# A change to a kernel

A Trainium2 kernel in raw Bass. Each change is traced through the code before it is run; then its result is given, and at the end why.

## The inputs

From the reference program:

~~~python
D_MODEL = 1024
BATCH = 1
SEQ = 512
DEPTH = 2
N_MIXERS = 2
N_A = (DEPTH + N_MIXERS - 1) // N_MIXERS
N_B = DEPTH // N_MIXERS
RWKV_HEAD = 64
RWKV_HEADS = D_MODEL // RWKV_HEAD
D_DECAY_LORA = max(32, int(round(1.8 * D_MODEL ** 0.5 / 32)) * 32)
D_AAA_LORA = max(32, int(round(1.8 * D_MODEL ** 0.5 / 32)) * 32)
D_MV_LORA = max(32, int(round(1.3 * D_MODEL ** 0.5 / 32)) * 32)
D_GATE_LORA = max(32, int(round(0.6 * D_MODEL ** 0.8 / 32)) * 32)
GN_EPS = RWKV_HEAD * 1e-5
ATT_HEADS = 16
ATT_HEAD_DIM = D_MODEL // ATT_HEADS
KV_LATENT = 128
IDX_HEADS = 8
IDX_DIM = 64
TOPK_MAX = 256
TOPK_DIV = 4
Q_BLOCK = 128
DSA_PROJ = ATT_HEADS * ATT_HEAD_DIM + KV_LATENT + IDX_HEADS * IDX_DIM + IDX_DIM + IDX_HEADS
REL_BUCKETS = 32
REL_MAX_DIST = 128
FFN_HIDDEN = -(-8 * D_MODEL // (3 * 256)) * 256
DEEPNORM_ALPHA = (2 * DEPTH) ** 0.25
DEEPNORM_BETA = (8 * DEPTH) ** -0.25
LN_EPS = 1e-5
DEPTH_2 = 1
D_CONV = D_MODEL // 2
CONV_WIDTH = 31
M_INNER = D_MODEL // 2
def setup_inputs(seed=0):
    out = dict(first_inputs(seed))
    for name, value in second_inputs(seed + 1).items():
        if name != "x":
            out[name + "_2"] = value
    return out
def setup_inputs(seed=0):
    import zlib
    import numpy as np
    out = dict(_drawn_inputs(seed))
    spreads = {}
    factors = {'rwkv_w1': 8.0,
     'rwkv_w2': 8.0,
     'rwkv_a1': 4.34,
     'rwkv_a2': 4.394,
     'rwkv_k_k': 8.0,
     'rwkv_k_a': 5.073,
     'rwkv_lnx_g': 8.0,
     'rwkv_lnx_b': 7.549,
     'dsa_kv_norm': 8.0,
     'b_ada_2': 3.035,
     'g_norm1_2': 8.0,
     'conv_dw_b_2': 8.0,
     'conv_ln_g_2': 8.0,
     'conv_ln_b_2': 8.0,
     'qk_conv_b_2': 8.0,
     'm_norm_g_2': 8.0,
     'g_norm2_2': 4.995,
     'b_rg_2': 8.0,
     'b_re_2': 7.502,
     'g_final_2': 2.756}
    for name, (base, spread) in spreads.items():
        noise = np.random.default_rng([zlib.crc32(name.encode()), seed]).standard_normal(out[name].shape)
        drawn = base * np.exp(spread * noise) if base else spread * noise
        out[name] = __import__('jax').numpy.asarray(drawn.astype(out[name].dtype))
    for name, factor in factors.items():
        out[name] = (out[name] * factor).astype(out[name].dtype)
    return out
~~~

## The kernel

This version passes the check below. Parts that the changes do not touch are left out, as marked.

~~~python
import math
from contextlib import ExitStack
import concourse.bass as bass
import numpy as np
from concourse import mybir
from concourse.alu_op_type import AluOpType as ALU
F32 = mybir.dt.float32
I32 = mybir.dt.int32
U32 = mybir.dt.uint32
F32R = mybir.dt.float32r
ACT = mybir.ActivationFunctionType
AX = mybir.AxisListType
P = 128
D = 1024
T = 512
KD = D // P
NT = T // P
HALF = 512
# ... lines 19 to 60 left out
    def sem(self, name):
        sem = self.nc.alloc_semaphore(f"{self.phase}_{name}")
        self.sems.append(sem)
        return sem
# ... lines 65 to 73 left out
def spread(row, n=P):
    return row.rearrange("(a d) -> a d", a=1).broadcast_to([n, row.shape[0]])
# ... lines 76 to 84 left out
def swiglu(nc, phase, stay, z_loaded, mod, w_in, w_out, ln_g, ln_b, x_out, x_stored, next_cond, next_w, next_b, next_mod, norm=None, squares=None, ahead=None):
# ... lines 86 to 93 left out
    x, ident, sc, sh = (stay[n] for n in ("x", "ident", "sc", "sh"))
    with ExitStack() as ctx:
        room = Room(nc, ctx, phase)
# ... lines 97 to 120 left out
        cond = room.sb("cond", [P, KD])
        sig = room.sb("sig", [P, KD])
        room.gap(160)
        ones = room.sb("ones", [P, P], F32R)
# ... lines 125 to 129 left out
        bank = [room.ps(f"bank{i}", [P, HALF]) for i in range(8)]
        names = """v_loaded affine_loaded gt_loaded xT_psum xT_done xT_split hidden sil_done act_done down_used
                   y_psum steps root var_done normed wi_highs wi_split wo_gated wo_highs wo_split act_steps
                   cond_loaded sig_done cond_done nsteps nsum_done n_psum nrow_done nbias_zero first_high first_split nsum_high squared eps_done"""
# ... lines 134 to 139 left out
        row = lambda v: v.rearrange("(a n) -> a n", a=1)
# ... lines 141 to 146 left out
        with nc.Block() as block:
            @block.sync
            def _(sp):
                def load_piece(p, b):
                    cols = bass.ds(p * PIECE, PIECE)
                    sp.dma_start(nw[:, b, :, :], next_w_v[:, :, cols]).then_inc(nw_loaded[b], 16)
                    sp.dma_start(nbias[0:1, b, :], row(next_b)[:, cols]).then_inc(nw_loaded[b], 16)
# ... lines 154 to 200 left out
            def _(pool):
                pool.dma_start(cond[:, :], by_lane(next_cond)).then_inc(s["cond_loaded"], 16)
# ... lines 203 to 214 left out
            def _(pe):
                for k in range(KD):
                    for t in range(NT):
                        last = nc.tensor.transpose(bank[k][:, t * P:(t + 1) * P], x[:, t, k:D:KD], ident[:, :])
                    last.then_inc(s["xT_psum"], 1)
                pe.wait_ge(s["xT_done"], 2)
                pe.wait_ge(s["cond_done"], 1)
                def next_sum(p, b):
                    pe.wait_ge(s["nsum_done"], p + 2)
                    pe.wait_ge(s["nrow_done"], p + 1)
                    nc.tensor.matmul(bank[4 + b][:, 0:PIECE], ones[:, :], nsum_high[:, b, :], start=True, stop=False)
                    nc.tensor.matmul(bank[4 + b][:, 0:PIECE], ones[:, :], nsum_low[:, b, :], start=False, stop=True).then_inc(s["n_psum"], 1)
# ... lines 227 to 286 left out
            def _(act):
                def next_row(p, b):
# ... lines 289 to 292 left out
                    act.dma_start(row(next_mod)[:, bass.ds(p * PIECE, PIECE)], nrow[:, b, :]).then_inc(nstored[b], 16)
# ... lines 294 to 299 left out
                for k in range(KD):
                    act.wait_ge(s["xT_psum"], k + 1)
                    nc.scalar.activation(xT[:, k, :], bank[k][:, :], ACT.Identity, bias=sh[:, k:k + 1],
                                         scale=sc[:, k:k + 1]).then_inc(s["xT_done"], 1)
                act.wait_ge(s["cond_loaded"], 16)
                nc.scalar.activation(sig[:, :], cond[:, :], ACT.Sigmoid).then_inc(s["sig_done"], 1)
# ... lines 306 to 335 left out
                if squares is not None:
                    act.wait_ge(s["squared"], NT - 1)
                    act.wait_ge(s["eps_done"], 1)
                    nc.scalar.activation(squares[:, 0:NT - 1], squares[:, 0:NT - 1], ACT.Sqrt, scale=1.0 / D, bias=stay["eps"][:, :])
# ... lines 340 to 342 left out
            def _(dve):
# ... lines 344 to 350 left out
                nc.vector.tensor_scalar(ones[:, :], ident[:, :], 0.0, 1.0, ALU.mult, ALU.add).then_inc(s["cond_done"], 1)
# ... lines 352 to 372 left out
                def next_piece(p, b):
                    dve.wait_ge(nw_loaded[b], per_piece(p, 32, b))
                    total = nsum[:, b, :]
                    for k in range(KD):
                        if k > 1:
                            dve.wait_ge(s["nsteps"], p * SUMS + k - 1)
                        if k == 1:
                            ins = nc.vector.tensor_scalar(nsum_odd[:, :], nw[:, b, k, :], cond[:, k:k + 1], None, ALU.mult)
                        else:
                            out = nsum_odd[:, :] if k % 2 else total
                            ins = nc.vector.scalar_tensor_tensor(out=out, in0=nw[:, b, k, :], scalar=cond[:, k:k + 1],
# ... lines 384 to 401 left out
                link(nc.vector.tensor_tensor(cond[:, :], cond[:, :], sig[:, :], ALU.mult))
# ... lines 403 to 462 left out
HEADS = 16
# ... lines 464 to 470 left out
HALF_P = P // 2
def rwkv_project(nc, room, buf, stay, x_in, cond_in, ada_w, ada_b, w, ident_dram, head_rows_dram, masks_dram):
    AR, BT, KT, V, G, PC, BON, cond = (buf[n] for n in ("AR", "BT", "KT", "V", "G", "PC", "BON", "cond"))
    V_low, G_high = buf["V_low"], buf["G_high"]
    xs_own, own_low, ident = stay["xs"], stay["h_high"], stay["ident"]
    xx = room.sb("xx", [P, KD, T])
    raw, low = zip(*(room.shared((f"raw{i}", [P, KD, QUARTER], F32), (f"low{i}", [P, KD, QUARTER], F32R)) for i in range(3)))
    high = [room.sb(f"high{i}", [P, KD, QUARTER], F32R) for i in range(2)]
# ... lines 479 to 490 stand in the diff
    mu = room.sb("mu", [P, 6, KD])
    vec_rows = room.sb("vec_rows", [5 * KD, P])
    vec = room.sb("vec", [P, 6, KD])
    head_of = room.sb("head_of", [P, KD, SUM_ROWS // 2])
    nrm, inv_low, bonus = room.shared(("nrm", [SUM_ROWS, T], F32), ("inv_low", [SUM_ROWS, T], F32R), ("bonus", [SUM_ROWS, T], F32))
# ... lines 496 to 508 left out
    a1 = wide[2][:, o1:o2].rearrange("p (k n) -> p k n", k=KD)
    w2 = wide[2][0:R_W, o2:o2 + D]
    a2 = wide[2][HALF_P:HALF_P + R_A, o2:o2 + D]
    g1 = wide[0][:, 0:KD * R_G].rearrange("p (k n) -> p k n", k=KD)
    g2a = wide[1][:, 0:D]
# ... lines 514 to 527 stand in the diff
    selector_loaded = room.sem("selector_loaded")
    selector_done = room.sem("selector_done")
    ring_loaded = [room.sem(f"ring_loaded{i}") for i in range(3)]
    weight_high = room.sem("weight_high")
    weight_split = room.sem("weight_split")
    consts = room.sem("consts")
    vec_psum = room.sem("vec_psum")
    vec_done = room.sem("vec_done")
    xT_psum = room.sem("xT_psum")
# ... lines 537 to 563 left out
    jobs += [(n, q) for n in ("R", "K") for q in range(KD)] + [("V", j) for j in range(4 * NT)]
# ... lines 565 to 571 left out
    def last_job(n):
        return ("R", 2 * n + 1) if n < 4 else ("K", 2 * (n - 4) + 1) if n < 8 else ("V", 4 * (n - 8) + 3)
    def quarter_loaded(n):
        return ring_loaded[n % 3], 16 * (n // 3 + 1) + (64 if n % 3 == 2 else 0)
    with nc.Block() as block:
        @block.sync
        def _(sp):
# ... lines 579 to 588 stand in the diff
                sp.dma_start(raw[n % 3][:, :, :], lane(w["rkv"][m])[:, :, c * QUARTER:(c + 1) * QUARTER]).then_inc(ring_loaded[n % 3], 16)
            for dst, src in ((w1, lane(w["w1"])), (a1, lane(w["a1"])), (w2, w["w2"]), (a2, w["a2"])):
                sp.dma_start(dst, src).then_inc(ring_loaded[2], 16)
            load_quarter(0)
            load_quarter(1)
# ... lines 594 to 604 left out
        def _(pool):
            for n in range(2):
                pool.dma_start(bias[:, n, :], by_lane(ada_b[n * D:(n + 1) * D])).then_inc(bias_loaded, 16)
            for n, name in enumerate(("w0", "a0", "k_k", "k_a", "r_k")):
                pool.dma_start(vec_rows[n * KD:(n + 1) * KD, :], w[name].rearrange("(q p) -> q p", p=P)).then_inc(rows_loaded, 16)
            for m in range(6):
                pool.dma_start(mu[:, m, :], by_lane(w["mu"][m])).then_inc(v_loaded, 16)
            pool.dma_start(head_rows_raw, head_rows_dram).then_inc(selector_loaded, 16)
            pool.wait_ge(h_done, KD)
# ... lines 614 to 636 stand in the diff
                    who, count = taker[n - 4]
                    pe.wait_ge(act_took if who == "act" else dve_took, count)
            def pair_sums(into, q):
                for odd in range(2):
                    n = q + odd
                    rows = slice(odd * SUM_ROWS // 2, (odd + 1) * SUM_ROWS // 2)
                    last = nc.tensor.matmul(into[rows, :], head_of[:, n, :], sq[:, odd, :], start=(q == 0), stop=(q == KD - 2), skip_group_check=True)
# ... lines 644 to 660 left out
            for n, (name, q) in enumerate(jobs):
                bank_free(n)
                out = bank[n % 4]
                if name in ("Hw", "Ha"):
                    s, weight, R = (0, w1, R_W) if name == "Hw" else (1, a1, R_A)
                    rows = out[0:R, :] if name == "Hw" else out[HALF_P:HALF_P + R, :]
# ... lines 667 to 670 left out
                elif name in ("Z", "A"):
                    pe.wait_ge(act_took, 1 if name == "Z" else 2)
                    weight, x = (w2, hid[0:R_W, 0, :]) if name == "Z" else (a2, hid[HALF_P:HALF_P + R_A, 0, :])
# ... lines 674 to 686 left out
                elif name == "V":
# ... lines 688 to 694 left out
                elif name == "Hg":
                    pe.wait_ge(ring_loaded[0], 16 * 5)
                    rows = P if q == 0 else R_G2
                    for k in range(KD):
                        pe.wait_ge(xs_done, KD * 5 + k + 1)
                        last = nc.tensor.matmul(out[0:rows, :], g1[:, k, q * P:q * P + rows], xx[:, k, :],
# ... lines 701 to 709 left out
                if (name, q) == ("V", 0):
                    norm_sums(KD - 2)
                if name == "V" and 7 <= q < 7 + KD:
                    spread_inverse(q - 7)
                if name == "V" and q >= 4 * NT - KD and q % 2:
# ... lines 715 to 718 left out
                    pe.wait_ge(bonus_done, 1)
                    for t in range(NT):
                        last = nc.tensor.transpose(bank[7][:, t * SUM_ROWS:(t + 1) * SUM_ROWS], bonus[:, t * P:(t + 1) * P], ident[0:SUM_ROWS, 0:SUM_ROWS])
                    last.then_inc(bonus_psum, 1)
        @block.scalar
# ... lines 724 to 729 stand in the diff
                nc.scalar.activation(hT[:, k, 1:T + 1], bank[k][:, :], ACT.Identity, bias=sh[:, k:k + 1],
                                     scale=sc[:, k:k + 1]).then_inc(h_done, 1)
            def arrived(name, q):
                n = number[(name, q)]
                act.wait_ge(job_done, n + 1)
                return bank[n % 4]
# ... lines 736 to 752 left out
            act.wait_ge(vec_done, 2)
            nc.scalar.activation(hid[0:R_W, 0, :], arrived("Hw", 0)[0:R_W, :], ACT.Tanh).then_inc(act_took, 1)
            nc.scalar.copy(hid[HALF_P:HALF_P + R_A, 0, :], arrived("Ha", 0)[HALF_P:HALF_P + R_A, :]).then_inc(act_took, 1)
            for q in range(KD):
                nc.scalar.activation(BT[:, q, :], arrived("Z", q)[:, :], ACT.Sigmoid, bias=vec[:, W0, q:q + 1]).then_inc(act_took, 1)
                nc.scalar.activation(AR[:, q, 0, :], arrived("A", q)[:, :], ACT.Sigmoid, bias=vec[:, A0, q:q + 1]).then_inc(act_took, 1)
# ... lines 759 to 763 left out
            for q in range(KD):
# ... lines 765 to 768 left out
                nc.scalar.activation(KT[:, q, :], AR[:, q, 0, :], ACT.Identity, bias=vec[:, KA1, q:q + 1], scale=vec[:, KA, q:q + 1]).then_inc(exps_done, 1)
# ... lines 770 to 796 left out
            def value(j):
                c, t = divmod(j, NT)
                nc.scalar.copy(V[:, t, c * QUARTER:(c + 1) * QUARTER], arrived("V", j)[:, 0:QUARTER]).then_inc(act_took, 1)
# ... lines 800 to 819 left out
        def _(dve):
            link = chain(dve, steps)
            link(nc.vector.memset(resets[:, :], 1.0))
            nc.vector.memset(resets[:, 0:T:CHUNK], 0.0).then_inc(consts, 1)
            link(nc.vector.memset(head_of[:, :, :], 0.0))
            for q in range(KD):
                link(nc.vector.memset(head_of[0:HD, q, 2 * q:2 * q + 1], 1.0))
                last = nc.vector.memset(head_of[HD:P, q, 2 * q + 1:2 * q + 2], 1.0)
# ... lines 828 to 853 stand in the diff
            dve.wait_ge(v_loaded, 16 * 6)
            def mix_one(into, m, k):
                nc.vector.scalar_tensor_tensor(out=into[:, k, :], in0=xx[:, k, :], scalar=mu[:, m, k:k + 1],
                                               in1=hT[:, k, 1:T + 1], op0=ALU.mult, op1=ALU.add).then_inc(xs_done, 1)
            def quarter_low(n):
                dve.wait_ge(weight_high, n + 1)
                low_half(nc.vector, flat(low[n % 3]), flat(raw[n % 3]), flat(high[n % 2])).then_inc(weight_split, 1)
# ... lines 861 to 864 left out
            for k in range(KD):
                dve.wait_ge(h_done, k + 1)
                link(nc.vector.tensor_tensor(xx[:, k, :], hT[:, k, 0:T], hT[:, k, 1:T + 1], ALU.subtract))
# ... lines 868 to 907 left out
            def key(q):
# ... lines 909 to 912 left out
                nc.vector.tensor_scalar(kk[:, s, :], bank[n % 4][:, :], vec[:, KK, q:q + 1], None, ALU.mult).then_inc(kk_done, 1)
# ... lines 914 to 937 left out
            def bonus_part(q):
                if q >= 2:
                    dve.wait_ge(rk_used, q // 2 * 2)
                nc.vector.scalar_tensor_tensor(out=sq[:, q % 2, :], in0=AR[:, q, 1, :], scalar=vec[:, RK, q:q + 1], in1=KT[:, q, :],
# ... lines 942 to 944 left out
            for q in range(KD):
# ... lines 946 to 948 left out
                mix_one(xx, 5, q)
# ... lines 950 to 953 left out
def rwkv_buffers(room):
    return {
# ... lines 956 to 958 left out
        **dict(zip(("V_low", "V"), room.shared(("V_low", [P, KD, T], F32R), ("V", [P, NT, D], F32)))),
# ... lines 960 to 981 left out
def rwkv_chunks(nc, room, buf, Y, acc, stay, ada_w, ada_b):
    AR, BT, KT, V, PC, cond = (buf[n] for n in ("AR", "BT", "KT", "V", "PC", "cond"))
    HQ = KD // 2
    ada = room.sb("ada", [P, 2, 2 * D])
# ... lines 986 to 990 left out
    ident = stay["ident"]
# ... lines 992 to 1010 left out
    ada_loaded = [room.sem(f"ada_loaded{i}") for i in range(2)]
# ... lines 1012 to 1028 left out
    with nc.Block() as block:
        @block.sync
        def _(sp):
            for n in range(2 * KD):
# ... lines 1033 to 1035 left out
                sp.dma_start(ada[:, h, :], ada_w.rearrange("(p k) n -> p k n", k=KD)[:, k, 2 * D * (h + 1):2 * D * (h + 2)]).then_inc(ada_loaded[h], 16)
        @block.gpsimd
        def _(pool):
            nc.gpsimd.memset(S[:, 0, :, :], 0.0).then_inc(s["s_zeroed"], 1)
            nc.gpsimd.memset(acc[:, :], 0.0).then_inc(s["acc_zeroed"], 1)
            pool.wait_ge(s["acc_zeroed"], 1)
            pool.dma_start(acc[0:1, :], ada_b.rearrange("(a n) -> a n", a=1)[:, 2 * D:6 * D]).then_inc(s["acc_biased"], 16)
        @block.tensor
        def _(pe):
            def matmul(out, lhs, rhs, start=True, stop=True):
                return nc.tensor.matmul(out, lhs, rhs, start=start, stop=stop, skip_group_check=True)
# ... lines 1047 to 1093 left out
            def added(a, first=False):
# ... lines 1095 to 1105 left out
            def values(t, e):
                for q in range(KD):
                    for cc in range(2):
                        last = matmul(pC[own[cc], e, q * CHUNK:(q + 1) * CHUNK], MK[own[cc], e, q, 0, :], V[own[cc], t, head(q, e)])
                last.then_inc(s["z_psum"], 1)
            def own_values(t, e):
                for q in range(KD):
                    for cc in range(2):
                        matmul(pC[own[cc], e, q * HD:(q + 1) * HD], MK[own[cc], e, q, 1, :], V[own[cc], t, head(q, e)], start=q == 0, stop=False)
            pe.wait_ge(buf["masks_loaded"], 16)
            for t in range(NT):
# ... lines 1117 to 1152 left out
                added(0, True)
                pe.wait_ge(s["w1_done"], 2 * t + 2)
                pe.wait_ge(s["x_done"], kept(t, 1, 0) + 1)
                added(1)
                for level in range(2, LEVELS):
# ... lines 1158 to 1166 left out
                    if level < LEVELS - 1:
                        pe.wait_ge(s["xt_done"], turn(t, level, 0) + 1)
                        added(0)
# ... lines 1170 to 1179 left out
                        added(1)
# ... lines 1181 to 1186 left out
                for q in range(KD):
                    for e in range(2):
                        for cc in range(2):
                            matmul(pD[own[e], cc, q * HD:(q + 1) * HD], Ktok[own[cc], head(q, e)], V[own[cc], t, head(q, e)], start=q == 0, stop=False)
# ... lines 1191 to 1221 left out
        def _(act):
# ... lines 1223 to 1234 left out
            def moments(t):
                act.wait_ge(s["mean_done"], t + 1)
                for h in range(HEADS):
                    if h >= SPARES:
                        act.wait_ge(s["square_done"], HEADS * t + h - SPARES + 1)
                    nc.scalar.activation(spare[:, h % SPARES, :], Y[:, t, h * HD:(h + 1) * HD], ACT.Square, bias=nmean[:, t, h:h + 1],
# ... lines 1241 to 1243 left out
                nc.scalar.activation(rstd[:, t, :], rstd[:, t, :], ACT.Sqrt, scale=1.0 / HD, bias=gn_eps[:, :]).then_inc(s["root_done"], 1)
            def normed(t, first=0, last=HEADS):
# ... lines 1246 to 1248 left out
                for h in range(first, last):
                    rows = Y[:, t, h * HD:(h + 1) * HD]
                    nc.scalar.activation(rows, rows, ACT.Identity, scale=rstd[:, t, h:h + 1], bias=nmean[:, t, h:h + 1]).then_inc(s["norm_done"], 1)
# ... lines 1252 to 1296 left out
        def _(dve):
# ... lines 1298 to 1303 left out
            def add_modulation(first, count):
                for i in range(first, first + count):
                    n, side = divmod(i, 2)
                    k, h = divmod(n, 2)
                    dve.wait_ge(ada_loaded[h], 16 * (k + 1))
# ... lines 1309 to 1312 left out
                    into = acc[:, 2 * D * h + side * HALF_ADD:2 * D * h + (side + 1) * HALF_ADD]
                    nc.vector.scalar_tensor_tensor(out=into, in0=ada[:, h, side * HALF_ADD:(side + 1) * HALF_ADD], scalar=cond[:, k:k + 1], in1=into,
# ... lines 1315 to 1320 left out
            def bonus(t):
                dve.wait_ge(s["k_psum"], 2 * t + 2)
                nc.vector.tensor_tensor(KT[:, :, t * P:(t + 1) * P].rearrange("p q (e i) -> p q e i", e=2),
                                        V[:, t, :].rearrange("p (q e i) -> p q e i", e=2, i=HD),
# ... lines 1325 to 1394 left out
def rwkv_finish(nc, room, buf, Y, acc, stay, next_w_in, z_loaded, x_in, mod, w, ln_g, ln_b):
# ... lines 1396 to 1399 left out
    G = buf["G"][:, :, :].rearrange("p t (a n) -> p (t a) n", n=T)
    mean, rvar = (buf[n][:, LAST, :] for n in ("nmean", "rstd"))
    x, ident, sc, sh = (stay[n] for n in ("x", "ident", "sc", "sh"))
# ... lines 1403 to 1410 left out
    ones = room.sb("ones", [P, P])
    row = room.sb("row", [1, 3 * D])
# ... lines 1413 to 1415 left out
    bank = [room.ps(f"bank{i}", [P, HALF]) for i in range(8)]
# ... lines 1417 to 1424 left out
    mod_psum = room.sem("mod_psum")
# ... lines 1426 to 1448 left out
    with nc.Block() as block:
        @block.sync
        def _(sp):
# ... lines 1452 to 1455 left out
            sp.dma_start(x_first, x_in.rearrange("(t p) d -> p t d", p=P)).then_inc(loaded, 16)
# ... lines 1457 to 1461 left out
        def _(pool):
            nc.gpsimd.memset(ones[:, :], 1.0).then_inc(ones_set, 1)
# ... lines 1464 to 1467 left out
        def _(pe):
# ... lines 1469 to 1483 left out
            for n in range(8):
# ... lines 1485 to 1489 left out
                nc.tensor.matmul(bank[(n + 1) % 4][0:lanes, :], ones[:, 0:lanes], acc[:, n * HALF:(n + 1) * HALF], start=True, stop=True).then_inc(mod_psum, 1)
# ... lines 1491 to 1508 left out
        def _(act):
            def take_mod(n):
                act.wait_ge(mod_psum, n + 1)
                if n < 2:
                    nc.scalar.activation(gt[:, n * HALF:(n + 1) * HALF], bank[(n + 1) % 4][:, :], ACT.Identity, bias=1.0).then_inc(mod_took, 1)
                else:
                    nc.scalar.copy(row[:, (n - 2) * HALF:(n - 1) * HALF], bank[(n + 1) % 4][0:1, :]).then_inc(mod_took, 1)
            def affine(t):
# ... lines 1517 to 1519 left out
                for n in range(KD):
                    nc.scalar.activation(z[:, t % 2, n, :], bank[4 + n // 4][:, (n % 4) * P:(n % 4 + 1) * P], ACT.Identity,
                                         scale=lnx[:, n:n + 1], bias=lnx[:, KD + n:KD + n + 1]).then_inc(z_done, 1)
# ... lines 1523 to 1537 left out
            affine(0)
# ... lines 1539 to 1548 left out
            act.dma_start(mod.rearrange("(a n) -> a n", a=1)[:, 3 * D:6 * D], row[:, :]).then_inc(row_stored, 16)
            affine(1)
# ... lines 1551 to 1554 left out
            affine(2)
            out_high(2)
            row_root(1)
            affine(3)
# ... lines 1559 to 1608 left out
def rwkv(nc, stay, next_w_in, z_loaded, x_in, cond_in, ada_w, ada_b, mod, w, ln_g, ln_b, ident_dram, masks_dram, head_rows_dram):
    with ExitStack() as ctx:
        buf = rwkv_buffers(Room(nc, ctx, "rwkv"))
        buf["cond"] = stay["cond"]
        with ExitStack() as inner:
            rwkv_project(nc, Room(nc, inner, "proj"), buf, stay, x_in, cond_in, ada_w, ada_b, w, ident_dram, head_rows_dram, masks_dram)
# ... lines 1615 to 1617 left out
        acc = stay["acc"]
        with ExitStack() as inner:
            rwkv_chunks(nc, Room(nc, inner, "chunks"), buf, Y, acc, stay, ada_w, ada_b)
        with ExitStack() as inner:
            rwkv_finish(nc, Room(nc, inner, "mixed"), buf, Y, acc, stay, next_w_in, z_loaded, x_in, mod, w, ln_g, ln_b)
# ... lines 1623 to 1642 left out
def dsa(nc, stay, next_w_in, z_loaded, x_in, x_stored, mod, w, ln_g, ln_b, buckets_dram, causal_dram, rows_dram, skew_dram):
    gate = mod[2 * D:3 * D]
    x, v, ident, sc, sh = (stay[n] for n in ("x", "v", "ident", "sc", "sh"))
# ... lines 1646 to 1652 left out
    with ExitStack() as ctx:
        room = Room(nc, ctx, "dsa")
        room.sems.append(x_stored)
        oT_high, hT = room.shared(("oT_high", [P, KD, T], F32R), ("hT", [P, KD, T], F32))
# ... lines 1657 to 1678 left out
        bias_r, bias = room.shared(("bias_r", [P, HEADS, T], F32R), ("bias", [P, HEADS, T], F32))
# ... lines 1680 to 1689 left out
        sums = room.sb("sums", [P, KD, 2 * NT])
# ... lines 1691 to 1703 left out
        bank = [room.ps(f"bank{i}", [P, HALF]) for i in range(8)]
        names = """v_loaded tail_loaded b_loaded u_loaded tok_loaded kidx_loaded xT_psum h_done job_done
# ... lines 1706 to 1720 left out
        GROUPS = [[(0, 2), (0, 0)], [(1, 2), (1, 0)], [(0, 3)], [(1, 3)], [(0, 1), (1, 1)]]
# ... lines 1722 to 1727 left out
        with nc.Block() as block:
            @block.sync
            def _(sp):
# ... lines 1731 to 1747 left out
                for t in range(NT):
                    sp.dma_start(x[:, t, :], x_in[t * P:(t + 1) * P, :]).then_inc(s["x_again_loaded"], 16)
                sp.wait_ge(s["normed"], NT)
            @block.gpsimd
            def _(pool):
# ... lines 1753 to 1763 left out
                for h in range(HEADS):
                    start = h * P * SKEW + P - 1
                    pool.dma_start(bias[:, h, :], skew_dram[start:start + P * (SKEW - 1)].rearrange("(p u) -> p u", p=P)[:, 0:T]).then_inc(s["bias_loaded"], 16)
# ... lines 1767 to 1773 left out
            def _(pe):
                for k in range(KD):
                    for t in range(NT):
                        last = nc.tensor.transpose(bank[k][:, t * P:(t + 1) * P], x[:, t, k:D:KD], ident[:, :])
                    last.then_inc(s["xT_psum"], 1)
# ... lines 1779 to 1782 left out
                def project(name, q):
# ... lines 1784 to 1786 left out
                    for k in range(KD):
                        if name == "tok":
                            pe.wait_ge(s["tok_loaded"], 32)
                            out, lhs, rhs = bank[n % 4][:, 0:LATENT + IDX_HEADS], hT[:, k, q * P:(q + 1) * P], w_tok[:, k, :]
# ... lines 1791 to 1799 left out
                        else:
                            slot = 1 - q // 4
                            pe.wait_ge(ring_loaded[slot], 16 if slot else 32)
                            out, lhs, rhs = bank[n % 4][:, :], ring(slot)[:, k, (q % 4) * P:(q % 4 + 1) * P], hT[:, k, :]
# ... lines 1804 to 1863 left out
                def logits(q):
# ... lines 1865 to 1867 left out
                    def masked(e, t):
                        nc.tensor.matmul(logits_at(e, t), ident_r[:, :], sel_r[:, OFF[t]:OFF[t] + NK[t]], start=True, stop=False,
                                         skip_group_check=True)
                    def scored(e, t):
                        rows = slice(HD * e, HD * (e + 1))
                        return nc.tensor.matmul(logits_at(e, t), qT[rows, q, t * P:(t + 1) * P], kT[rows, q, 0:NK[t]], start=False, stop=True,
                                                skip_group_check=True)
# ... lines 1875 to 1884 left out
                    nc.tensor.matmul(bank[4][:, :].rearrange("p (e n) -> p e n", e=2), ident_r[:, :],
                                     sel_r[:, OFF[1]:OFF[1] + NK[1]].rearrange("p (a n) -> p a n", a=1).broadcast_to([P, 2, NK[1]]),
                                     start=True, stop=False, skip_group_check=True)
# ... lines 1888 to 1906 left out
                def output(q, first):
# ... lines 1908 to 1912 left out
                    for ks in (0, 1) if first else (2, 3):
                        for e in range(2):
                            rows = slice(HD * e, HD * (e + 1))
                            last = nc.tensor.matmul(bank[5][rows, ks * P:T], v[:, ks, (2 * q + e) * HD:(2 * q + e + 1) * HD], p_blocks(q, e, ks),
                                                    start=(ks == 0), stop=(ks == NT - 1), skip_group_check=True)
# ... lines 1918 to 1947 left out
            def _(act):
                for k in range(KD):
                    act.wait_ge(s["xT_psum"], k + 1)
                    nc.scalar.activation(hT[:, k, :], bank[k][:, :], ACT.Identity, bias=sh[:, k:k + 1], scale=sc[:, k:k + 1]).then_inc(s["h_done"], 1)
# ... lines 1952 to 2003 left out
                def exponentials(q, group):
                    act.wait_ge(s["max_done"], 5 * q + group + 1)
                    for e, t in GROUPS[group]:
                        part = L[:, q % 2, e, OFF[t]:OFF[t] + NK[t]]
                        col = COLUMN[e, t]
                        ins = nc.scalar.activation(part, part, ACT.Exp, bias=nmax[:, q % 2, col:col + 1], accum_out=sums[:, q, col:col + 1])
# ... lines 2010 to 2051 left out
            def _(dve):
                link = chain(dve, s["steps"])
                nc.vector.tensor_copy(ident_r[:, :], ident[:, :]).then_inc(s["ident_done"], 1)
                for k in range(KD):
                    dve.wait_ge(s["h_done"], k + 1)
                    nc.vector.tensor_copy(h_high[:, k, :], hT[:, k, :]).then_inc(s["h_highs"], 1)
                    dve.wait_ge(s["h_highs"], k + 1)
                    low_half(nc.vector, h_low[:, k, :], hT[:, k, :], h_high[:, k, :]).then_inc(s["h_split"], 1)
# ... lines 2060 to 2101 left out
                def maxima(q, group):
# ... lines 2103 to 2105 left out
                    for e, t in GROUPS[group]:
                        col = COLUMN[e, t]
                        ins = link(nc.vector.tensor_tensor_reduce(L[:, q % 2, e, OFF[t]:OFF[t] + NK[t]], logits_at(e, t), bias[:, 2 * q + e, T - NK[t]:T],
# ... lines 2109 to 2179 left out
def hybrid(nc, stay, blocks_at, blocks_loaded, x_in, x_stored, mod, w, upto_dram, pick_dram):
    gate = mod[2 * D:3 * D]
    x, hT_high, ident, sc, sh = (stay[n] for n in ("x", "h_high", "ident", "sc", "sh"))
# ... lines 2183 to 2185 left out
    with ExitStack() as ctx:
        room = Room(nc, ctx, "hyb")
        room.sems.append(x_stored)
        hT, hT_low, w_out0 = room.shared(("hT", [P, KD, T], F32), ("hT_low", [P, KD, T], F32R), ("w_out0", [P, KD, HALF], F32))
# ... lines 2190 to 2227 left out
        ones = room.sb("ones", [P, P])
# ... lines 2229 to 2231 left out
        bank = [room.ps(f"bank{i}", [P, HALF]) for i in range(5)]
        num = room.ps("num", [P, 2, HALF])
        bank += [num[:, 0, :], num[:, 1, :], room.ps("bank7", [P, HALF])]
        names = """rows_loaded c_loaded v_loaded if_loaded wc_loaded wm_loaded wo_loaded last_squared root xn_done vec_psum vec_done xT_psum h_done
# ... lines 2236 to 2266 left out
        with nc.Block() as block:
            @block.sync
            def _(sp):
                for n, (_, c0, _) in enumerate(blocks):
                    if n == 1:
                        sp.wait_ge(s["if_zeroed"], 1)
                        for row, i0 in ((0, I0), (F_ROW, F0)):
                            sp.dma_start(w_if[:, :, row:row + M_HEADS], w_in[:, :, i0:i0 + M_HEADS]).then_inc(s["if_loaded"], 16)
# ... lines 2275 to 2291 left out
                for t in range(NT):
                    sp.dma_start(x[:, t, :], x_in[t * P:(t + 1) * P, :]).then_inc(s["x_again_loaded"], 16)
# ... lines 2294 to 2302 left out
            def _(pe):
                for k in range(KD):
# ... lines 2305 to 2308 left out
                    last.then_inc(s["xT_psum"], 1)
                pe.wait_ge(s["rows_loaded"], 16 * 6)
# ... lines 2311 to 2316 left out
                last.then_inc(s["vec_psum"], 1)
# ... lines 2318 to 2331 left out
                pe.wait_ge(s["vec_done"], 2)
# ... lines 2333 to 2457 left out
            def _(act):
                nc.scalar.activation(xn[:, NT - 1, :], x[:, NT - 1, :], ACT.Square, accum_out=ssq[:, NT - 1:NT]).then_inc(s["last_squared"], 1)
                act.wait_ge(s["last_squared"], 1)
                nc.scalar.activation(ssq[:, NT - 1:NT], ssq[:, NT - 1:NT], ACT.Sqrt, scale=1.0 / D, bias=eps[:, :]).then_inc(s["root"], 1)
                act.dma_start(pm[0:WIDTH, 0, 0:D_CONV], w["conv_dw_w"]).then_inc(s["rows_loaded"], 16)
                for n, name in enumerate(("conv_dw_b", "conv_ln_g", "conv_ln_b")):
                    act.dma_start(pm[WIDTH + n:WIDTH + n + 1, 0, 0:D_CONV], w[name].rearrange("(a n) -> a n", a=1)).then_inc(s["rows_loaded"], 16)
                act.dma_start(pm[0:QK_WIDTH, 1, 0:2 * M_INNER], w["qk_conv_w"]).then_inc(s["rows_loaded"], 16)
                act.dma_start(pm[QK_WIDTH:QK_WIDTH + 1, 1, 0:2 * M_INNER], w["qk_conv_b"].rearrange("(a n) -> a n", a=1)).then_inc(s["rows_loaded"], 16)
# ... lines 2467 to 2470 left out
                for k in range(KD):
                    act.wait_ge(s["xT_psum"], k + 1)
                    nc.scalar.activation(hT[:, k, :], bank[k][:, :], ACT.Identity, bias=sh[:, k:k + 1], scale=sc[:, k:k + 1]).then_inc(s["h_done"], 1)
                act.wait_ge(s["if_loaded"], 32)
                act.wait_ge(s["vec_psum"], 1)
                nc.scalar.copy(w_if_high[:, :, :], w_if[:, :, :]).then_inc(s["if_high"], 1)
                take_high(1)
                act.wait_ge(s["vec_done"], 2)
                act.wait_ge(s["if_psum"], 1)
                for n, row in enumerate((0, F_ROW)):
                    nc.scalar.activation(gates[:, n, :], bank[4][row:row + M_HEADS, :], ACT.Identity, bias=bif[:, n:n + 1]).then_inc(s["if_taken"], 1)
# ... lines 2482 to 2484 left out
                nc.scalar.activation(gates[:, 3, :], gates[:, 3, :], ACT.Ln, bias=1.0).then_inc(s["ln_done"], 1)
# ... lines 2486 to 2564 left out
            def _(dve):
# ... lines 2566 to 2580 left out
                for k in range(KD):
# ... lines 2582 to 2585 left out
                    low_half(nc.vector, hT_low[:, k, :], hT[:, k, :], hT_high[:, k, :]).then_inc(s["h_split"], 1)
# ... lines 2587 to 2589 left out
                dve.wait_ge(s["vec_psum"], 1)
                nc.vector.tensor_copy(vec1[:, :, :].rearrange("p q n -> p (q n)"), bank[2][:, 0:CQ * NV]).then_inc(s["vec_done"], 1)
                nc.vector.tensor_copy(vec2[:, :, :].rearrange("p q n -> p (q n)"), bank[2][:, CQ * NV:CQ * NV + KD * (QK_WIDTH + 1)]).then_inc(s["vec_done"], 1)
                low(1)
                dve.wait_ge(s["vec_done"], 2)
# ... lines 2595 to 2791 left out
GROUPS = 4
PER_GROUP = 8
EXPERTS = GROUPS * PER_GROUP
# ... lines 2795 to 2798 left out
UNITS = T * PICKS // P + EXPERTS + 2
# ... lines 2800 to 2810 left out
def descending():
    row = np.concatenate([8 - np.arange(PER_GROUP), 4 - np.arange(GROUPS), np.arange(P)])
    return np.repeat(row[None].astype(np.float32), P, axis=0)
def moe(nc, stay, mod, w, earlier_dram, numbers_dram, empty_dram, desc_dram, h_dram, table_dram, ys_dram, out):
    with ExitStack() as ctx:
# ... lines 2816 to 2824 left out
        rows_loaded = [keep.sem(f"{n}_rows_loaded") for n in ("gt", "gf")]
# ... lines 2826 to 2838 left out
def route(nc, room, stay, mod, w, earlier_dram, numbers_dram, empty_dram, desc_dram, h_dram, table_dram,
          weight, units, raw, low, loaded, w_views, xn, first_unit):
    shift, scale = mod[3 * D:4 * D], mod[4 * D:5 * D]
    x, ident = stay["x"], stay["ident"]
# ... lines 2843 to 2845 left out
    hT = room.sb("hT", [P, KD, T])
# ... lines 2847 to 2851 left out
    earlier = room.sb("earlier", [P, P])
    ones = room.sb("ones", [P, P])
# ... lines 2854 to 2876 left out
    before = room.sb("before", [1, UNITS, EXPERTS])
    u_exp = room.sb("u_exp", [1, 3, UNITS])
    bank = [room.ps(f"bank{i}", [P, HALF]) for i in range(8)]
# ... lines 2880 to 2892 left out
    with nc.Block() as block:
        @block.sync
        def _(sp):
            for n, row in enumerate((scale, w["g_norm"], shift)):
                sp.dma_start(lanes[:, n, :], by_lane(row)).then_inc(s["lanes_loaded"], 16)
# ... lines 2898 to 2922 left out
        def _(pe):
# ... lines 2924 to 2957 left out
            nc.tensor.matmul(bank[5][:, 0:NT * EXPERTS].rearrange("p (t e) -> p t e", e=EXPERTS), earlier[:, :], any_pick[:, :, :],
                             start=False, stop=True, skip_group_check=True).then_inc(s["rank_psum"], 1)
# ... lines 2960 to 2970 left out
        def _(act):
            nc.scalar.activation(h[:, late, :], x[:, late, :], ACT.Square, accum_out=ssq[:, late:late + 1]).then_inc(s["last_squared"], 1)
            act.wait_ge(s["last_squared"], 1)
            nc.scalar.activation(ssq[:, late:late + 1], ssq[:, late:late + 1], ACT.Sqrt, scale=1.0 / D, bias=eps[:, :]).then_inc(s["root"], 1)
            act.wait_ge(s["lanes_loaded"], 16 * 3)
            act.wait_ge(s["lanes_done"], 1)
            for k in range(KD):
                act.wait_ge(s["hT_psum"], k + 1)
                nc.scalar.activation(hT[:, k, :], bank[k][:, :], ACT.Identity, scale=lanes[:, 0, k:k + 1], bias=lanes[:, 2, k:k + 1]).then_inc(s["hT_done"], 1)
            act.wait_ge(s["b_loaded"], 16 * 2)
            act.wait_ge(s["lgT_psum"], 1)
            nc.scalar.activation(lgT[:, :], bank[0][0:ROUTES, :], ACT.Identity, bias=b_r[:, :]).then_inc(s["lgT_done"], 1)
# ... lines 2983 to 2999 left out
        def _(dve):
            link = chain(dve, s["steps"])
            tt, ts = nc.vector.tensor_tensor, nc.vector.tensor_scalar
            nc.vector.memset(ones[:, :], 1.0).then_inc(s["ones_done"], 1)
# ... lines 3004 to 3070 left out
            row = ends[0:1, :].rearrange("p (a e) -> p a e", a=1).broadcast_to([1, UNITS, EXPERTS])
# ... lines 3072 to 3089 left out
def experts(nc, room, raw, low, first_unit, loaded, w_views, stay, mod, w, h_dram, table_dram, ys_dram, units, rows_loaded):
# ... lines 3091 to 3098 left out
    ident = stay["ident"]
# ... lines 3100 to 3130 left out
    with nc.Block() as block:
        @block.sync
        def _(sp):
# ... lines 3134 to 3148 left out
            for h, row in enumerate((mod[5 * D:6 * D], w["g_final"])):
                sp.dma_start(xg[h][:, :], spread(row)).then_inc(rows_loaded[h], 16)
        @block.gpsimd
        def _(pool):
# ... lines 3153 to 3185 left out
            pool.wait_ge(s["rows_loaded"], 16)
# ... lines 3187 to 3232 left out
        def _(act):
# ... lines 3234 to 3264 left out
            act.dma_start(rows[:, :, :], table_dram.rearrange("(u p) c -> p u c", p=P)).then_inc(s["rows_loaded"], 16)
# ... lines 3266 to 3306 left out
def combine(nc, room, stay, ys_dram, weight, out, rows_loaded):
# ... lines 3308 to 3316 left out
    with nc.Block() as block:
# ... lines 3318 to 3327 left out
        def _(act):
# ... lines 3329 to 3331 left out
            def root(t):
                act.wait_ge(s["added"], t + 1)
# ... lines 3334 to 3336 left out
                nc.scalar.activation(ssq[:, t:t + 1], ssq[:, t:t + 1], ACT.Sqrt, scale=1.0 / D, bias=eps[:, :]).then_inc(s["root"], 1)
# ... lines 3338 to 3343 left out
        def _(dve):
            link = chain(dve, s["steps"])
            def mix(t):
# ... lines 3347 to 3351 left out
                nc.vector.tensor_tensor(x[:, t, :], x[:, t, :], y0, ALU.add).then_inc(s["added"], 1)
# ... lines 3353 to 3374 left out
        room = Room(nc, ctx, "stay")
# ... lines 3376 to 3382 left out
        stay.update(ident=room.sb("ident", [P, P]))
# ... lines 3384 to 3411 left out
    arrays.update(ident=np.eye(P, dtype=np.float32), masks=chunk_masks(), buckets=distance_buckets(), causal=causal_block(),
                  head_rows=head_rows(), upto=upto_block(), picks=head_picks(), earlier=earlier_block(), numbers=token_rows(), empty=empty_slots(), desc=descending())
# ... lines 3414 to 3420 left out
~~~

## The check

Each version is built for the chip and then run in the instruction-level simulator with its race detector on. The run must end, and the outputs must be finite and agree with the reference within bounds. A version can fail by a data race, a semaphore race, a deadlock, NaN or inf, wrong values, a read of memory that it has not written, or a refusal by the build. The simulator fills memory that was never written with NaN and refuses most reads of bytes that still belong to an earlier tile. The race detector takes semaphore waits and drains, with what follows from them, as order. Queue order serves between TensorE's matmuls and transposes, except in the row-tile case below; on another engine it does not order a compute instruction's write after an earlier compute instruction's read, whatever the distance. It also counts as data races, when nothing orders them, two engines on one PSUM bank and 32-partition quadrant, reads included; two matmuls from different row tiles of one tiling mode into one bank and quadrant; and two Pool instructions in which different Q7 cores both read or both write the same 16 partitions, the cores being counted from each operand's start partition. A wait on an engine's compute instruction covers its earlier compute instructions. Most reads of SBUF or PSUM bytes last written under another tensor's name are refused, padding included.

## Change 1, to the kernel above

~~~diff
--- before.py
+++ after.py
@@ -479,12 +479,12 @@
     hT = room.sb("hT", [P, KD, T + 1])
     G_xs = G[:, :, :].rearrange("p t (a n) -> p (t a) n", n=T)
     V_xs = V[:, :, :].rearrange("p t (a n) -> p (t a) n", n=T)
-    acc = xx[:, 0:KD // 2, :].rearrange("p k n -> p (k n)")
     ada = [v.rearrange("p (h n) -> p h n", n=2 * D)[:, h, :]
            for v, count in ((AR[:, :, :, :].rearrange("p q a t -> p (q a t)"), 4), (BT[:, :, :].rearrange("p q t -> p (q t)"), 2),
                             (KT[:, :, :].rearrange("p q t -> p (q t)"), 2)) for h in range(count)]
     sig = room.sb("sig", [P, KD])
     ones = room.sb("ones", [P, 1])
+    mod_sums = hT[:, 0, 0:HALF]
     bias = room.sb("bias", [P, 2, KD])
     affine = room.sb("affine", [P, 2, KD])
     sh, sc = affine[:, 0, :], affine[:, 1, :]
@@ -514,14 +514,15 @@
     g2b = wide[1][0:R_G2, D:2 * D]
     bank = [room.ps(f"bank{i}", [P, HALF]) for i in range(8)]
     ident_loaded = room.sem("ident_loaded")
-    x_loaded = room.sem("x_loaded")
+    x_loaded = [room.sem(f"x_loaded{t}") for t in range(NT)]
     v_loaded = room.sem("v_loaded")
     cond_loaded = room.sem("cond_loaded")
     ada_loaded = [room.sem(f"ada_loaded{k}") for k in range(KD)]
     bias_loaded = room.sem("bias_loaded")
     sig_done = room.sem("sig_done")
     cond_done = room.sem("cond_done")
-    added = room.sem("added")
+    mod_psum = room.sem("mod_psum")
+    mod_taken = room.sem("mod_taken")
     sums_psum = room.sem("sums_psum")
     sc_done = room.sem("sc_done")
     rows_loaded = room.sem("rows_loaded")
@@ -579,10 +580,9 @@
             sp.dma_start(cond[:, :], by_lane(cond_in)).then_inc(cond_loaded, 16)
             sp.dma_start(ident[:, :], ident_dram).then_inc(ident_loaded, 16)
             for k in range(KD):
-                if k == 4:
-                    for t in range(NT):
-                        sp.dma_start(V[:, t, :], x_in[t * P:(t + 1) * P, :]).then_inc(x_loaded, 16)
                 sp.dma_start(ada[k], ada_w.rearrange("(p k) n -> p k n", k=KD)[:, k, 0:2 * D]).then_inc(ada_loaded[k], 16)
+            for t in range(NT):
+                sp.dma_start(V[:, t, :], x_in[t * P:(t + 1) * P, :]).then_inc(x_loaded[t], 16)
             lane = lambda m: m.rearrange("(p k) n -> p k n", k=KD)
             def load_quarter(n):
                 m, c = divmod(n, 4)
@@ -614,23 +614,39 @@
             pool.dma_start(buf["masks"][:, :, :], masks_dram).then_inc(buf["masks_loaded"], 16)
         @block.tensor
         def _(pe):
-            pe.wait_ge(ident_loaded, 16)
-            pe.wait_ge(rows_loaded, 16 * 5)
-            nc.tensor.transpose(bank[7][:, 0:5 * KD], vec_rows[:, :], ident[0:5 * KD, 0:5 * KD]).then_inc(vec_psum, 1)
-            pe.wait_ge(x_loaded, 16 * NT)
+            pe.wait_ge(cond_done, 2)
             for k in range(KD):
-                if k == 7:
-                    pe.wait_ge(vec_done, 1)
-                    pe.wait_ge(added, KD)
+                pe.wait_ge(ada_loaded[k], 16)
+                for j in range(4):
+                    last = nc.tensor.matmul(bank[7][32 * j:32 * j + 1, :], cond[:, k:k + 1], ada[k][:, j * HALF:(j + 1) * HALF],
+                                            start=(k == 0), stop=(k == KD - 1), skip_group_check=True)
+                    if k == KD - 1:
+                        last.then_inc(mod_psum, 1)
+                if k == 3:
+                    pe.wait_ge(ident_loaded, 16)
+                    pe.wait_ge(rows_loaded, 16 * 5)
+                    nc.tensor.transpose(bank[6][:, 0:5 * KD], vec_rows[:, :], ident[0:5 * KD, 0:5 * KD]).then_inc(vec_psum, 1)
+            pe.wait_ge(vec_done, 1)
+            for t in range(NT):
+                pe.wait_ge(x_loaded[t], 16)
+                for k in range(KD - 1):
+                    last = nc.tensor.transpose(bank[k][:, t * P:(t + 1) * P], V[:, t, k:D:KD], ident[:, :])
+                    if t == NT - 1:
+                        last.then_inc(xT_psum, 1)
+                if t == 1:
+                    pe.wait_ge(mod_taken, 4)
                     for n in range(2):
                         for m in range(KD):
-                            last = nc.tensor.matmul(bank[7][:, n * KD + m:n * KD + m + 1], acc[:, n * D + m:(n + 1) * D:KD], ones[:, :],
-                                                    start=True, stop=True, skip_group_check=True)
-                    last.then_inc(sums_psum, 1)
-                    pe.wait_ge(sc_done, 1)
-                for t in range(NT):
-                    last = nc.tensor.transpose(bank[k][:, t * P:(t + 1) * P], V[:, t, k:D:KD], ident[:, :])
-                last.then_inc(xT_psum, 1)
+                            for e in range(2):
+                                row = 32 * (2 * n + e)
+                                last = nc.tensor.matmul(bank[7][e * HALF_P:(e + 1) * HALF_P, n * KD + m:n * KD + m + 1], mod_sums[row:row + 1, m:HALF:KD],
+                                                        ones[row:row + 1, :], start=True, stop=True, skip_group_check=True)
+                                if (n, m) == (1, KD - 1):
+                                    last.then_inc(sums_psum, 1)
+            pe.wait_ge(sc_done, 1)
+            for t in range(NT):
+                last = nc.tensor.transpose(bank[KD - 1][:, t * P:(t + 1) * P], V[:, t, KD - 1:D:KD], ident[:, :])
+            last.then_inc(xT_psum, 1)
             pe.wait_ge(h_done, KD)
             def bank_free(n):
                 if n >= 4:
@@ -724,6 +740,9 @@
         def _(act):
             act.wait_ge(cond_loaded, 16)
             nc.scalar.activation(sig[:, :], cond[:, :], ACT.Sigmoid).then_inc(sig_done, 1)
+            act.wait_ge(mod_psum, 4)
+            for j in (2, 3):
+                nc.scalar.copy(mod_sums[32 * j:32 * j + 1, :], bank[7][32 * j:32 * j + 1, :]).then_inc(mod_taken, 1)
             act.wait_ge(sc_done, 1)
             for k in range(KD):
                 act.wait_ge(xT_psum, k + 1)
@@ -828,26 +847,21 @@
                 if q < KD - 1:
                     link(last)
             last.then_inc(consts, 1)
-            nc.vector.memset(hT[:, :, 0:1], 0.0)
             nc.vector.memset(ones[:, :], 1.0).then_inc(cond_done, 1)
             dve.wait_ge(sig_done, 1)
             nc.vector.tensor_tensor(cond[:, :], cond[:, :], sig[:, :], ALU.mult).then_inc(cond_done, 1)
             dve.wait_ge(cond_done, 2)
             dve.wait_ge(vec_psum, 1)
-            nc.vector.tensor_copy(vec[:, 0:5, :].rearrange("p a q -> p (a q)"), bank[7][:, 0:5 * KD]).then_inc(vec_done, 1)
+            nc.vector.tensor_copy(vec[:, 0:5, :].rearrange("p a q -> p (a q)"), bank[6][:, 0:5 * KD]).then_inc(vec_done, 1)
             dve.wait_ge(vec_done, 1)
             nc.vector.tensor_scalar(vec[:, KA1, :], vec[:, KA, :], -1.0, 1.0, ALU.mult, ALU.add).then_inc(vec_done, 1)
             dve.wait_ge(bias_loaded, 32)
             link(nc.vector.tensor_scalar(bias[:, 1, :], bias[:, 1, :], 1.0, None, ALU.add))
-            for k in range(KD):
-                dve.wait_ge(ada_loaded[k], 16)
-                if k == 0:
-                    nc.vector.tensor_scalar(acc, ada[k], cond[:, k:k + 1], None, ALU.mult).then_inc(added, 1)
-                else:
-                    dve.wait_ge(added, k)
-                    nc.vector.scalar_tensor_tensor(out=acc, in0=ada[k], scalar=cond[:, k:k + 1], in1=acc,
-                                                   op0=ALU.mult, op1=ALU.add).then_inc(added, 1)
-            dve.wait_ge(sums_psum, 1)
+            dve.wait_ge(mod_psum, 4)
+            for j in range(2):
+                nc.vector.tensor_copy(mod_sums[32 * j:32 * j + 1, :], bank[7][32 * j:32 * j + 1, :]).then_inc(mod_taken, 1)
+            dve.wait_ge(sums_psum, 2)
+            nc.vector.memset(hT[:, :, 0:1], 0.0)
             nc.vector.tensor_tensor(affine[:, :, :].rearrange("p n k -> p (n k)"), bank[7][:, 0:2 * KD],
                                     bias[:, :, :].rearrange("p n k -> p (n k)"), ALU.add).then_inc(sc_done, 1)
             dve.wait_ge(vec_done, 2)
~~~

### Trace

1. The diff, hunk by hunk.
- Names: `acc` in `xx` goes. `mod_sums = hT[:, 0, 0:HALF]` comes in, 512 fp32 columns of existing space.
- Semaphores: `x_loaded` becomes four, one per token tile. `added` goes, and `mod_psum` and `mod_taken` are added.
- SP: the eight `ada` loads go first, then the four loads of `V`.
- TensorE: the modulation becomes 32 matmuls into bank 7, rows 0, 32, 64 and 96. The `vec` transpose moves to bank 6. The x transposes run t outermost for banks 0..6. Lane sums go into bank 7, and k = 7 is transposed last.
- ScalarE: copies of bank 7 rows 64 and 96 into `mod_sums`.
- VectorE: `vec` is taken from bank 6, rows 0 and 32 are copied, the memset of column 0 of `hT` moves behind `sums_psum`, and the eight accumulations go.

2. Loads. `ada[0..3]` lie in `AR`, `ada[4..5]` in `BT`, `ada[6..7]` in `KT`; x goes to `V`. No two of these views meet, so the new order of issue shares no bytes. Each `ada_loaded[k]` gets one increment of 16, met by `pe.wait_ge(ada_loaded[k], 16)`. Each `x_loaded[t]` also gets 16 once. One semaphore per in-flight load means no partial counts can mix.

3. Are the operands of the first matmuls ready? `pe.wait_ge(cond_done, 2)`: increment 1 is the memset of `ones`, increment 2 the product in `cond`. Both are VectorE instructions, so value 2 covers both. `cond[:, k:k + 1]` is [128, 1] and `ada[k][:, j * HALF:(j + 1) * HALF]` is [128, 512]; the output is [1, 512], one bank exactly.

4. Accumulation groups. At k = 0, j = 0..3 start groups at partitions 0, 32, 64 and 96 of bank 7; at k = 3 all add; at k = 7 all stop. Four groups are open in one bank. By the Trainium skill's PSUM page, a start clears the bank's bits only on the quadrants written, so j = 1 leaves quadrant 0 alone. All contract over 128 rows, hence one full row tile with four column tiles. Sums stay right and no row-tile conflict arises here.

5. Bank 6. At k = 3 the `vec_rows` transpose waits for identity and rows, then raises `vec_psum`. VectorE waits for that, copies, and raises `vec_done`. `pe.wait_ge(vec_done, 1)` stands before the x transposes that write bank 6, closing the read-then-write order.

6. Evacuation of bank 7. Only the k = 7 matmuls increment, so `mod_psum` reaches 4 after j = 3. ScalarE reads quadrants 2 and 3, VectorE quadrants 0 and 1. Could they collide when run together? Different quadrants of the bank do not conflict, and both engines write fp32 SBUF rows of their own. `mod_taken` reaches 2 + 2 = 4, which TensorE awaits before writing bank 7 again. The transposes of t = 0, 1 meanwhile touch banks 0..6 only.

7. Indexing of the lane sums. For n = 0, e = 0: row 0 holds columns 0..511. For n = 1, e = 1: row 96 holds 1536..2047. `m:HALF:KD` yields 64 elements, so output lane e * 64 + i gets column n * 1024 + e * 512 + m + 8i = n * 1024 + m + 8 * lane. That equals the old stride-8 slice. `ones[row:row + 1, :]` is set on all 128 partitions and starts on the same row. The values are as intended.

8. Row tiles of those same matmuls. Contraction is one partition, at start rows 0, 32, 64 and 96, so each lies in its own 32-row tile; the row position follows where `lhsT` and `rhs` start. Output is 64 partitions, column position 0 or 64. All 32 matmuls therefore have one tiling mode.
- n = 0, m = 0: e = 0 is row tile 0 into partitions 0..63; e = 1 is row tile 32 into 64..127. Disjoint quadrants.
- n = 0, m = 7: again row tile 0 into 0..63, column 7; row tile 32 into 64..127.
- n = 1, m = 0: e = 0 has `row = 64`, row tile 64, into partitions 0..63, column 8. e = 1 has row tile 96 into 64..127.
Within one n the halves never meet. Across n, row tiles 0 and 64 both write bank 7, quadrants 0 and 1, and row tiles 32 and 96 both write quadrants 2 and 3.

9. Does anything order n = 0 before n = 1? The loops hold no wait between them; `pe.wait_ge(mod_taken, 4)` is before both. The only increments are at `(n, m) == (1, KD - 1)`, after the crossing. Disjoint columns 0..7 and 8..15 do not help, since the conflict is by bank and quadrant. The Trainium skill's PSUM page says different row tiles may not access one bank at the same time and leaves the synchronisation to software; its TensorE page describes matmuls on different tiles overlapping within a few nanoseconds. In-order completion does not prevent overlapping writes. Queue order does not serve across row tiles in this check, so the pair is an unordered conflict.

10. Readers after it. `sums_psum` gets two increments, and VectorE waits for 2, then clears column 0 and adds. The last increment comes from e = 1, following e = 0. The memset cannot overtake the matmuls' reads of `mod_sums`. `sc_done` follows the memset, ScalarE waits for it before writing `hT[:, k, 1:T + 1]`, and the later `xx` subtraction waits for `h_done`, so column 0 is ordered too.

11. Progress. VectorE's wait on `vec_psum` needs TensorE at k = 3, which needs only loads and `cond_done`. `xT_psum` counts seven at t = 3, then the eighth after `sc_done`; ScalarE's first wait after `sc_done` is met. Bank 7 is rewritten by k = 7 only after `sc_done`. No cycle appears. Removing `acc` frees `xx` of its early writer, and its remaining printed writes come later.

12. Forecast: build and progress look sound, and the arithmetic matches. The first fault should be the lane sums of n = 1 issued from row tiles 64 and 96 into bank 7 quadrants that row tiles 0 and 32 have just written, with no semaphore between. It is present on every schedule, so a data race on the PSUM bank is expected.

Verdict before the run: it fails with a data race (chance of passing: 10 in 100).

### Result

The version failed with a data race.

~~~text
PsumBankConflict: PSUM bank conflict (core 0): PE WRITE(proj_bank7) and the earlier PE WRITE(proj_bank7) both use PSUM bank 7, partitions 0-31, and nothing orders them: the earlier instruction is PE instruction #62 and engine PE is only synchronized with PE instructions through #33. PSUM collision: two Tensor Engine matmuls from different row tiles (stationary operands at SBUF partitions 0 and 64, tiling mode 32x64) write the same PSUM bank quadrant (partitions 0-63 and 0-63) without ordering. The PE array runs different row tiles of one tiling mode concurrently; on trn2 this is NRT error 1004 (PSUM_COLLISION) at 4 or more fp32 columns per matmul and silently wrong sums at 1-2 columns.
Prior Instruction I-193 :  PE Matmult out=[dt.float32@proj_bank7_set+7:[[512, 64], [1, 1]]] in=[dt.float32@proj_ones_set:[[1, 1], [1, 1]], dt.float32@proj_hT_set+7:[[4104, 1], [8, 64]]] start_tensor_calc=True stop_tensor_calc=True tile_size=(32, 64) tile_position=(0, 0) 
Current Instruction I-195 :  PE Matmult out=[dt.float32@proj_bank7_set+8:[[512, 64], [1, 1]]] in=[dt.float32@proj_ones_set+64:[[1, 1], [1, 1]], dt.float32@proj_hT_set+262656:[[4104, 1], [8, 64]]] start_tensor_calc=True stop_tensor_calc=True tile_size=(32, 64) tile_position=(64, 0) 
~~~

## Trying a fix

Step 9 found it. I-193 is `n, m, e = 0, 7, 0` (row tile 0, column 7) and I-195 is `1, 0, 0` (row tile 64, column 8), both on partitions 0-63 of `proj_bank7`. A completion wait between the two `n` passes must cover both halves.

~~~diff
--- before.py
+++ after.py
@@ -637,4 +637,6 @@
                     pe.wait_ge(mod_taken, 4)
                     for n in range(2):
+                        if n == 1:
+                            pe.wait_ge(sums_psum, 2)
                         for m in range(KD):
                             for e in range(2):
@@ -642,5 +644,5 @@
                                 last = nc.tensor.matmul(bank[7][e * HALF_P:(e + 1) * HALF_P, n * KD + m:n * KD + m + 1], mod_sums[row:row + 1, m:HALF:KD],
                                                         ones[row:row + 1, :], start=True, stop=True, skip_group_check=True)
-                                if (n, m) == (1, KD - 1):
+                                if m == KD - 1:
                                     last.then_inc(sums_psum, 1)
             pe.wait_ge(sc_done, 1)
@@ -861,5 +863,5 @@
             for j in range(2):
                 nc.vector.tensor_copy(mod_sums[32 * j:32 * j + 1, :], bank[7][32 * j:32 * j + 1, :]).then_inc(mod_taken, 1)
-            dve.wait_ge(sums_psum, 2)
+            dve.wait_ge(sums_psum, 4)
             nc.vector.memset(hT[:, :, 0:1], 0.0)
             nc.vector.tensor_tensor(affine[:, :, :].rearrange("p n k -> p (n k)"), bank[7][:, 0:2 * KD],
~~~

Both `n = 0` halves now raise `sums_psum` at `m = 7`, and TensorE waits for 2 before row tiles 64 and 96 write. The `n = 1` increments follow that wait, so they cannot satisfy it early; VectorE now needs all 4. The awaited matmuls are already issued, so no cycle arises. The new risk is a count in a left-out line; a fault hidden behind the first, in the moved `hT` or `ada` uses, is the larger doubt. Chance of passing: 86 in 100.

The patched version passed the check.

The pass confirms that the wait between the two `n` passes suffices, and that 4 increments fit the waits that the simulator met; it was not run on a chip. The patch cures the fault: both `n = 0` halves complete before row tiles 64 and 96 write. It gives up the overlap of the two `n` passes and keeps the rest of the change. The try's doubts about a left-out count and a hidden fault did not come true in this check.

## Why change 1 failed

The rule that decides the case is the one that step 9 cites from the PSUM page, and the message repeats it: different row tiles of one tiling mode may not write one bank and quadrant unordered, whatever the columns. The kernel before the change contracted `acc` over all 128 partitions, so its sums shared one row tile and queue order served. The hazard is real on trn2: at 1-2 columns per matmul the sums are silently wrong, and these matmuls have one column.

The trace in hindsight. Steps 8 and 9 decided it. The 32 modulation matmuls (8 * 4) and 32 lane sums (2 * 8 * 2) recount correctly. The patched version keeps the modulation groups, the two-engine evacuation of bank 7 and the `mod_sums` indexing, so its pass supports steps 4, 6 and 7 in the simulator.

To carry over. When a change makes matmuls contract over few partitions at varying start rows, list for each the row tile and the output bank and quadrants. Two row tiles of one tiling mode that reach one bank and quadrant need a semaphore wait or an explicit drain between them, or outputs in separate banks or quadrants; disjoint columns are not enough.
